# S5 tail rescheduled: final-state transposes moved ahead of the S5 output matmuls into the side PSUM banks, and the GELU low-part split moved from Vector to GpSimd

A Trainium2 kernel in raw Bass, reviewed for correctness before it was run.

## The reference

~~~python
import jax, jax.numpy as jnp
from jax import lax
import numpy as np
D_MODEL = 2048
BATCH = 1
SEQ = 256
DEPTH = 1
DEC_BATCH = 8
DEC_SEQ = 4
PAST_LEN = 2048
PAGE_SIZE = 128
SSM_EXPAND = 2
D_INNER = SSM_EXPAND * D_MODEL
HEAD_DIM = 64
SSM_HEADS = D_INNER // HEAD_DIM
N_GROUPS = 8
HEADS_PER_GROUP = SSM_HEADS // N_GROUPS
D_STATE = 128
CONV_WIDTH = 4
CONV_DIM = D_INNER + 2 * N_GROUPS * D_STATE
CHUNK = 128
S5_WIDTH = D_MODEL
S5_GROUP = 16
S5_GROUPS = S5_WIDTH // S5_GROUP
S5_STATE = 64
D_FF = ((8 * D_MODEL // 3 + 255) // 256) * 256
EPS = 1e-6
OFF_XBC = D_INNER
OFF_DT = OFF_XBC + CONV_DIM
OFF_U = OFF_DT + SSM_HEADS
OFF_GA = OFF_U + S5_WIDTH
OFF_GB = OFF_GA + D_MODEL
IN_DIM = OFF_GB + D_MODEL
kernel_name = 'hybrid_ssd_s5_gated_decoder_step'
def rms_norm(x, g):
    xf = x.astype(jnp.float32)
    y = xf * lax.rsqrt(jnp.mean(xf * xf, axis=-1, keepdims=True) + EPS)
    return (y * g.astype(jnp.float32)).astype(x.dtype)
def causal_conv(xbc, buf, w, b):
    L = xbc.shape[1]
    xfull = jnp.concatenate([buf.astype(xbc.dtype), xbc], axis=1)
    out = b
    for k in range(CONV_WIDTH):
        out = out + xfull[:, k:k + L] * w[k]
    return out, xfull[:, L:]
def ssd_chunked(x, dt, a, bm, cm, h0):
    bsz, L = x.shape[:2]
    q = min(CHUNK, L)
    nc = -(-L // q)
    pad = nc * q - L
    if pad:
        def padt(t):
            return jnp.pad(t, [(0, 0), (0, pad)] + [(0, 0)] * (t.ndim - 2))
        x, dt, bm, cm = padt(x), padt(dt), padt(bm), padt(cm)
    x = x.reshape(bsz, nc, q, N_GROUPS, HEADS_PER_GROUP, HEAD_DIM)
    dt = dt.reshape(bsz, nc, q, N_GROUPS, HEADS_PER_GROUP)
    bm = bm.reshape(bsz, nc, q, N_GROUPS, D_STATE)
    cm = cm.reshape(bsz, nc, q, N_GROUPS, D_STATE)
    acs = jnp.cumsum(dt * a.reshape(N_GROUPS, HEADS_PER_GROUP), axis=2)
    causal = jnp.tril(jnp.ones((q, q), bool))[:, :, None, None]
    seg = jnp.exp(jnp.where(causal, acs[:, :, :, None] - acs[:, :, None, :], -jnp.inf))
    xdt = x * dt[..., None]
    cb = jnp.einsum('bcqgn,bcsgn->bcqsg', cm, bm)
    y_diag = jnp.einsum('bcqsgj,bcsgjp->bcqgjp', cb[..., None] * seg, xdt)
    decay = jnp.exp(acs[:, :, -1:] - acs)
    states = jnp.einsum('bcsgn,bcsgjp->bcgjpn', bm, xdt * decay[..., None])
    chunk_decay = jnp.exp(acs[:, :, -1])
    def step(h, inp):
        s_c, d_c = inp
        return d_c[..., None, None] * h + s_c, h
    h_init = h0.reshape(bsz, N_GROUPS, HEADS_PER_GROUP, HEAD_DIM, D_STATE)
    h_final, h_prev = lax.scan(step, h_init, (jnp.moveaxis(states, 1, 0), jnp.moveaxis(chunk_decay, 1, 0)))
    h_prev = jnp.moveaxis(h_prev, 0, 1)
    y_off = jnp.einsum('bcqgn,bcgjpn->bcqgjp', cm, h_prev) * jnp.exp(acs)[..., None]
    y = (y_diag + y_off).reshape(bsz, nc * q, SSM_HEADS, HEAD_DIM)[:, :L]
    return y, h_final.reshape(bsz, SSM_HEADS, HEAD_DIM, D_STATE)
def s5_combine(e1, e2):
    ar1, ai1, br1, bi1 = e1
    ar2, ai2, br2, bi2 = e2
    ar = ar1 * ar2 - ai1 * ai2
    ai = ar1 * ai2 + ai1 * ar2
    br = ar2 * br1 - ai2 * bi1 + br2
    bi = ar2 * bi1 + ai2 * br1 + bi2
    return (ar, ai, br, bi)
def s5_branch(u, s_re0, s_im0, lam_re, lam_im, log_dt, b_re, b_im, c_re, c_im, d_skip, w_glu):
    f32 = jnp.float32
    bsz, L, _ = u.shape
    ug = u.astype(f32).reshape(bsz, L, S5_GROUPS, S5_GROUP)
    lr, li = lam_re.astype(f32), lam_im.astype(f32)
    step = jnp.exp(log_dt.astype(f32))[:, None]
    mag = jnp.exp(lr * step)
    ar, ai = mag * jnp.cos(li * step), mag * jnp.sin(li * step)
    den = lr * lr + li * li
    qr = ((ar - 1.0) * lr + ai * li) / den
    qi = (ai * lr - (ar - 1.0) * li) / den
    br, bi = b_re.astype(f32), b_im.astype(f32)
    bbar_re = qr[..., None] * br - qi[..., None] * bi
    bbar_im = qr[..., None] * bi + qi[..., None] * br
    bu_re = jnp.einsum('blgc,gnc->blgn', ug, bbar_re)
    bu_im = jnp.einsum('blgc,gnc->blgn', ug, bbar_im)
    a_re = jnp.broadcast_to(ar, (1, L, S5_GROUPS, S5_STATE))
    a_im = jnp.broadcast_to(ai, (1, L, S5_GROUPS, S5_STATE))
    acum_re, acum_im, s_re, s_im = lax.associative_scan(s5_combine, (a_re, a_im, bu_re, bu_im), axis=1)
    s0r = s_re0.astype(f32)[:, None]
    s0i = s_im0.astype(f32)[:, None]
    s_re = s_re + acum_re * s0r - acum_im * s0i
    s_im = s_im + acum_re * s0i + acum_im * s0r
    y = (jnp.einsum('blgn,gcn->blgc', s_re, c_re.astype(f32))
         - jnp.einsum('blgn,gcn->blgc', s_im, c_im.astype(f32)))
    y = y.reshape(bsz, L, S5_WIDTH) + d_skip.astype(f32) * u.astype(f32)
    v = jax.nn.gelu(y).astype(u.dtype) @ w_glu
    v1, v2 = jnp.split(v, 2, axis=-1)
    return v1 * jax.nn.sigmoid(v2), s_re[:, -1], s_im[:, -1]
def mixer(h, conv0, ssm0, s5r0, s5i0, lp):
    f32 = jnp.float32
    bsz, L, _ = h.shape
    proj = h @ lp['w_in']
    z = proj[..., :OFF_XBC]
    xbc = proj[..., OFF_XBC:OFF_DT]
    dt_raw = proj[..., OFF_DT:OFF_U]
    u = proj[..., OFF_U:OFF_GA]
    g_a = proj[..., OFF_GA:OFF_GB]
    g_b = proj[..., OFF_GB:]
    xbc, conv_new = causal_conv(xbc, conv0, lp['conv_w'], lp['conv_b'])
    xbc = jax.nn.silu(xbc)
    xs = xbc[..., :D_INNER].reshape(bsz, L, SSM_HEADS, HEAD_DIM).astype(f32)
    bm = xbc[..., D_INNER:D_INNER + N_GROUPS * D_STATE].reshape(bsz, L, N_GROUPS, D_STATE).astype(f32)
    cm = xbc[..., D_INNER + N_GROUPS * D_STATE:].reshape(bsz, L, N_GROUPS, D_STATE).astype(f32)
    dt = jax.nn.softplus(dt_raw.astype(f32) + lp['dt_bias'].astype(f32))
    a = -jnp.exp(lp['a_log'].astype(f32))
    y, ssm_new = ssd_chunked(xs, dt, a, bm, cm, ssm0.astype(f32))
    y = y + xs * lp['d_ssm'].astype(f32)[:, None]
    y = y.reshape(bsz, L, D_INNER) * jax.nn.silu(z.astype(f32))
    y_a = rms_norm(y, lp['norm_ssm']).astype(h.dtype) @ lp['w_ssm_out']
    y_b, s5r, s5i = s5_branch(u, s5r0, s5i0, lp['s5_lambda_re'], lp['s5_lambda_im'], lp['s5_log_dt'],
                              lp['s5_b_re'], lp['s5_b_im'], lp['s5_c_re'], lp['s5_c_im'], lp['s5_d'], lp['w_glu'])
    merged = jax.nn.sigmoid(g_a) * y_a + jax.nn.sigmoid(g_b) * y_b.astype(h.dtype)
    return merged @ lp['w_out'], ssm_new, conv_new, s5r, s5i
def swiglu(h, w_up, w_down):
    g, v = jnp.split(h @ w_up, 2, axis=-1)
    return (jax.nn.silu(g) * v) @ w_down
def trunk(x, ssm, conv, s5r, s5i, layers):
    new_ssm, new_conv, new_s5r, new_s5i = [], [], [], []
    for l in range(DEPTH):
        lp = layers[l]
        m, st_ssm, st_conv, st_r, st_i = mixer(rms_norm(x, lp['norm_mix_pre']), conv[l], ssm[l], s5r[l], s5i[l], lp)
        x = x + rms_norm(m, lp['norm_mix_post'])
        f = swiglu(rms_norm(x, lp['norm_ffn_pre']), lp['w_ffn_up'], lp['w_ffn_down'])
        x = x + rms_norm(f, lp['norm_ffn_post'])
        new_ssm.append(st_ssm)
        new_conv.append(st_conv)
        new_s5r.append(st_r)
        new_s5i.append(st_i)
    return x, jnp.stack(new_ssm), jnp.stack(new_conv), jnp.stack(new_s5r), jnp.stack(new_s5i)
def setup_inputs(seed: int = 0) -> dict:
    key = jax.random.key(seed)
    ks = iter(list(jax.random.split(key, 40)))
    f32 = jnp.float32
    def nrm(shape, scale):
        return scale * jax.random.normal(next(ks), shape, f32)
    def unif(shape, lo, hi):
        return jax.random.uniform(next(ks), shape, f32, lo, hi)
    dt0 = jnp.exp(unif((DEPTH, SSM_HEADS), float(np.log(1e-3)), float(np.log(1e-1))))
    lam_im = jnp.pi * jnp.arange(S5_STATE, dtype=f32)
    return {
        'x_prompt': nrm((BATCH, SEQ, D_MODEL), 1.0),
        'x_sample': nrm((DEC_BATCH, DEC_SEQ, D_MODEL), 1.0),
        'state_ssm': nrm((DEPTH, DEC_BATCH, SSM_HEADS, HEAD_DIM, D_STATE), 0.3),
        'state_conv': nrm((DEPTH, DEC_BATCH, CONV_WIDTH - 1, CONV_DIM), 1.0),
        'state_s5_re': nrm((DEPTH, DEC_BATCH, S5_GROUPS, S5_STATE), 0.3),
        'state_s5_im': nrm((DEPTH, DEC_BATCH, S5_GROUPS, S5_STATE), 0.3),
        'norm_mix_pre': 1.0 + nrm((DEPTH, D_MODEL), 0.02),
        'norm_mix_post': 1.0 + nrm((DEPTH, D_MODEL), 0.02),
        'norm_ffn_pre': 1.0 + nrm((DEPTH, D_MODEL), 0.02),
        'norm_ffn_post': 1.0 + nrm((DEPTH, D_MODEL), 0.02),
        'w_in': nrm((DEPTH, D_MODEL, IN_DIM), D_MODEL ** -0.5),
        'conv_w': nrm((DEPTH, CONV_WIDTH, CONV_DIM), CONV_WIDTH ** -0.5),
        'conv_b': nrm((DEPTH, CONV_DIM), 0.01),
        'dt_bias': dt0 + jnp.log(-jnp.expm1(-dt0)),
        'a_log': jnp.log(unif((DEPTH, SSM_HEADS), 1.0, 16.0)),
        'd_ssm': 1.0 + nrm((DEPTH, SSM_HEADS), 0.1),
        'norm_ssm': 1.0 + nrm((DEPTH, D_INNER), 0.02),
        'w_ssm_out': nrm((DEPTH, D_INNER, D_MODEL), D_INNER ** -0.5),
        's5_lambda_re': -0.5 + nrm((DEPTH, S5_GROUPS, S5_STATE), 0.01),
        's5_lambda_im': lam_im + nrm((DEPTH, S5_GROUPS, S5_STATE), 0.01),
        's5_log_dt': unif((DEPTH, S5_GROUPS), float(np.log(1e-3)), float(np.log(1e-1))),
        's5_b_re': nrm((DEPTH, S5_GROUPS, S5_STATE, S5_GROUP), (2 * S5_GROUP) ** -0.5),
        's5_b_im': nrm((DEPTH, S5_GROUPS, S5_STATE, S5_GROUP), (2 * S5_GROUP) ** -0.5),
        's5_c_re': nrm((DEPTH, S5_GROUPS, S5_GROUP, S5_STATE), (2 * S5_STATE) ** -0.5),
        's5_c_im': nrm((DEPTH, S5_GROUPS, S5_GROUP, S5_STATE), (2 * S5_STATE) ** -0.5),
        's5_d': nrm((DEPTH, S5_WIDTH), 0.5),
        'w_glu': nrm((DEPTH, S5_WIDTH, 2 * D_MODEL), S5_WIDTH ** -0.5),
        'w_out': nrm((DEPTH, D_MODEL, D_MODEL), D_MODEL ** -0.5),
        'w_ffn_up': nrm((DEPTH, D_MODEL, 2 * D_FF), D_MODEL ** -0.5),
        'w_ffn_down': nrm((DEPTH, D_FF, D_MODEL), D_FF ** -0.5),
    }
def reference(x_prompt, x_sample, state_ssm, state_conv, state_s5_re, state_s5_im,
              norm_mix_pre, norm_mix_post, norm_ffn_pre, norm_ffn_post,
              w_in, conv_w, conv_b, dt_bias, a_log, d_ssm, norm_ssm, w_ssm_out,
              s5_lambda_re, s5_lambda_im, s5_log_dt, s5_b_re, s5_b_im, s5_c_re, s5_c_im, s5_d, w_glu,
              w_out, w_ffn_up, w_ffn_down):
    layers = [dict(norm_mix_pre=norm_mix_pre[l], norm_mix_post=norm_mix_post[l],
                   norm_ffn_pre=norm_ffn_pre[l], norm_ffn_post=norm_ffn_post[l],
                   w_in=w_in[l], conv_w=conv_w[l], conv_b=conv_b[l], dt_bias=dt_bias[l],
                   a_log=a_log[l], d_ssm=d_ssm[l], norm_ssm=norm_ssm[l], w_ssm_out=w_ssm_out[l],
                   s5_lambda_re=s5_lambda_re[l], s5_lambda_im=s5_lambda_im[l], s5_log_dt=s5_log_dt[l],
                   s5_b_re=s5_b_re[l], s5_b_im=s5_b_im[l], s5_c_re=s5_c_re[l], s5_c_im=s5_c_im[l],
                   s5_d=s5_d[l], w_glu=w_glu[l], w_out=w_out[l],
                   w_ffn_up=w_ffn_up[l], w_ffn_down=w_ffn_down[l]) for l in range(DEPTH)]
    bp = x_prompt.shape[0]
    z_ssm = jnp.zeros((DEPTH, bp, SSM_HEADS, HEAD_DIM, D_STATE), jnp.float32)
    z_conv = jnp.zeros((DEPTH, bp, CONV_WIDTH - 1, CONV_DIM), x_prompt.dtype)
    z_s5 = jnp.zeros((DEPTH, bp, S5_GROUPS, S5_STATE), jnp.float32)
    y_prompt, ssm_p, conv_p, s5r_p, s5i_p = trunk(x_prompt, z_ssm, z_conv, z_s5, z_s5, layers)
    y_sample, ssm_s, conv_s, s5r_s, s5i_s = trunk(x_sample, state_ssm, state_conv, state_s5_re, state_s5_im, layers)
    return (y_prompt, y_sample, ssm_p, conv_p, s5r_p, s5i_p, ssm_s, conv_s, s5r_s, s5i_s)
_drawn_inputs = setup_inputs
def setup_inputs(seed=0):
    import zlib
    import numpy as np
    out = dict(_drawn_inputs(seed))
    spreads = {}
    factors = {'norm_mix_post': 3.461,
     'norm_ffn_pre': 3.351,
     'norm_ffn_post': 17.291,
     'conv_b': 3.58,
     'norm_ssm': 3.591,
     's5_lambda_re': 17.652,
     's5_c_re': 2.831,
     's5_c_im': 2.852}
    for name, (base, spread) in spreads.items():
        noise = np.random.default_rng([zlib.crc32(name.encode()), seed]).standard_normal(out[name].shape)
        drawn = base * np.exp(spread * noise) if base else spread * noise
        out[name] = __import__('jax').numpy.asarray(drawn.astype(out[name].dtype))
    for name, factor in factors.items():
        out[name] = (out[name] * factor).astype(out[name].dtype)
    return out
~~~

## The kernel before

This version passed the check below.

Parts that the change does not touch are left out, as marked.

~~~python
from contextlib import ExitStack
import numpy as np
import concourse.bass as bass
from concourse import mybir
F32 = mybir.dt.float32
F32R = mybir.dt.float32r
ALU = mybir.AluOpType
ACT = mybir.ActivationFunctionType
ds = bass.ds
P = 128
D_MODEL = 2048
SEQ = 256
DB = 8
DL = 4
T = SEQ + DB * DL
TOK = [(0, 128), (128, 128), (256, 32)]
D_INNER = 2 * D_MODEL
HD = 64
HEADS = D_INNER // HD
NG = 8
HG = HEADS // NG
NS = 128
CW = 4
CONV_DIM = D_INNER + 2 * NG * NS
# ... lines 25 to 27 left out
D_FF = 5632
EPS = 1e-6
OFF_XBC = D_INNER
OFF_B = OFF_XBC + D_INNER
OFF_DT = OFF_XBC + CONV_DIM
OFF_U = OFF_DT + HEADS
OFF_GA = OFF_U + D_MODEL
OFF_GB = OFF_GA + D_MODEL
KT = D_MODEL // P
RING = 4
LEAD = 3
SPL = 5
FT = D_FF // P
XR = 3 + SEQ + DB * (3 + DL)
XO = XR - 3
PAIRS = S5G // 2
NK = T // DL
PB = 8
TRIPLES = [(0, 3), (3, 3), (6, 2)]
TWO_PI_HI = 6.28125
TWO_PI_LO = float(2 * np.pi - 6.28125)
ROUND = 12582912.0
PI_IN = 3.1415925
GELU_C = float(np.sqrt(2 / np.pi))
GELU_A = 0.044715
# ... lines 53 to 55 left out
C_TAIL = C_IT1 + 28 * 7 + 40 - 28
C_GATE = C_TAIL + 8
C_GLU = C_GATE + 64
C_OUT = C_GLU + 64
C_UP = C_OUT + 32
C_DOWN = C_UP + 4 * FT
C_END = C_DOWN + 96
assert C_TAIL == 252 and C_END == 692
SHARED = {
# ... lines 65 to 82 left out
NAMES = ['x_prompt', 'x_sample', 'state_ssm', 'state_conv', 'state_s5_re', 'state_s5_im',
# ... lines 84 to 87 left out
OUTS = [('y_prompt', (1, SEQ, D_MODEL)), ('y_sample', (DB, DL, D_MODEL)),
# ... lines 89 to 100 left out
def build(nc, a, o):
# ... lines 102 to 107 left out
    xT_dram = nc.dram_tensor("xT_scratch", (P, KT * T), F32, kind="Internal").ap()
    x1_dram = nc.dram_tensor("x1_scratch", (P, KT * T), F32, kind="Internal").ap()
    u_dram = nc.dram_tensor("u_scratch", (D_MODEL, DL * NK), F32, kind="Internal").ap()
    y5_dram = nc.dram_tensor("y5_scratch", (D_MODEL, DL * NK), F32, kind="Internal").ap()
# ... lines 112 to 134 left out
    DT, DTA, ACS, DEC, CDEC = 0, 3, 6, 9, 12
# ... lines 136 to 251 left out
    with ExitStack() as ctx:
        acc = [ctx.enter_context(nc.psum_tensor(f"acc{i}", [P, 512], F32)) for i in range(4)]
        side = [ctx.enter_context(nc.psum_tensor(f"side{i}", [P, 512], F32)) for i in range(4)]
        s0, s1, s2, s3 = side
        sems = {}
        def sem(name):
            name, _ = SHARED.get(name, (name, 0))
            if name not in sems:
                sems[name] = ctx.enter_context(nc.semaphore(name))
# ... lines 261 to 291 left out
        def _(sp):
# ... lines 293 to 440 left out
            for q in range(4):
                sp.wait_ge(sem("s5_y_copied"), 4 * q + 4)
                if q == 3:
                    sp.wait_ge(*reach("ut_landed", 16))
                    sp.dma_start(ut5[:, 4:, :], u_tiles[:, 4:, :]).then_inc(sem("ut_landed"), 16)
                n = PAIRS // 4
                for g2 in range(2):
                    for j in range(4):
# ... lines 449 to 453 left out
                sp.dma_start(yt5[:, 4 * q:4 * q + 4, :], y5_dram.rearrange("(i p) t -> p i t", p=P)[:, 4 * q:4 * q + 4, :]).then_inc(sem("yt_landed"), 16)
            sp.wait_ge(*reach("fo_copied", 5))
            for k, (nm, nm2) in enumerate((('s5_re_prompt', 's5_re_sample'), ('s5_im_prompt', 's5_im_sample'))):
                sp.dma_start(o[nm][0, 0].rearrange("(p g) n -> p (g n)", g=2), fo5[:, k * 9, :]).then_inc(sem("s5_finals_stored"), 16)
                sp.dma_start(o[nm2][0].rearrange("b (p g) n -> p b (g n)", g=2), fo5[:, k * 9 + 1:k * 9 + 9, :]).then_inc(sem("s5_finals_stored"), 16)
            sp.wait_ge(sem("s5_finals_stored"), 64)
            with sp.Fori(0, 16) as k:
# ... lines 461 to 533 left out
                squares(g)
            pool.wait_ge(multiplied, C_GATE)
            pool.wait_ge(sem("y_split"), 4 * NG)
            groups_stored(pool)
            z = sem("s5_zeros")
            pool.memset(qbd[:, :, :, :], 0.0).then_inc(z, 1)
            pool.memset(sh5[:, :, :], 0.0).then_inc(z, 1)
            pool.memset(st5[:, :, :, 0:1], 0.0).then_inc(z, 1)
            pool.wait_ge(sem("c_ready"), 4)
            pool.memset(qbd2[:, :, :, :], 0.0).then_inc(z, 1)
            pool.wait_ge(z, 4)
            for k in range(3):
                n = 64 - 16 * (k + 1)
                for r in range(2):
                    v = sh5[:, k, r * 64:r * 64 + n]
                    pool.affine_select(out=v, in_=v, compare_op=ALU.not_equal, fill=1.0,
                                       base=-(r * 64 + 16 * (k + 1)), pattern=[[-1, n]],
                                       channel_multiplier=1).then_inc(z, 1)
            pool.wait_ge(sem("rstd_ready"), 1)
            pool.wait_ge(sem("ya_added"), 16 * NG)
            pool.tensor_tensor(ya[:, :, :], ya[:, :, :], bc(rstd[:, :], KT, 1), ALU.mult).then_inc(sem("ya_normed"), 1)
            pool.wait_ge(multiplied, C_GLU)
            for m in (obd, obd2, tbd):
                pool.memset(m[:, :, :, :], 0.0).then_inc(sem("s5_bd_zero"), 1)
        @block.scalar
        def _(act):
            copy = lambda out, in_, **k: nc.scalar.activation(out, in_, ACT.Copy, **k)
            pl = sem("params_landed")
            act.dma_start(vraw[0:96, 0, :], a['conv_w'][0, 0:2].rearrange("k (i p) -> (k i) p", p=P)).then_inc(pl, 16)
            act.dma_start(vraw[0:96, 1, :], a['conv_w'][0, 2:4].rearrange("k (i p) -> (k i) p", p=P)).then_inc(pl, 16)
            for k, nm in enumerate(('norm_mix_pre', 'norm_mix_post', 'norm_ffn_pre', 'norm_ffn_post')):
                act.dma_start(vraw[k * 16:(k + 1) * 16, 2, :], a[nm][0].rearrange("(i p) -> i p", p=P)).then_inc(pl, 16)
            act.dma_start(vraw[64:112, 2, :], a['conv_b'][0].rearrange("(i p) -> i p", p=P)).then_inc(pl, 16)
            act.dma_start(vraw[0:32, 3, :], a['norm_ssm'][0].rearrange("(i p) -> i p", p=P)).then_inc(pl, 16)
            act.dma_start(vraw[32:48, 3, :], a['s5_d'][0].rearrange("(i p) -> i p", p=P)).then_inc(pl, 16)
            for k, nm in enumerate(('dt_bias', 'a_log', 'd_ssm')):
                act.dma_start(rowv[:, k, :], a[nm].to_broadcast([P, HEADS])).then_inc(pl, 16)
            act.wait_ge(sem("x_landed"), 48)
            for c, (t0, n) in enumerate(TOK):
                wait(act, "x_squared", c)
                nc.scalar.activation(x_sq[0:n, :], xnat[0:n, c, :], ACT.Square, accum_out=sx[0:n, c:c + 1]).then_inc(sem("x_squared"), 1)
            act.wait_ge(sem("x_squared"), 3)
            act.wait_ge(sem("masks_made"), 20)
            nc.scalar.activation(sx[:, 0:2], sx[:, 0:2], ACT.Sqrt, scale=1.0 / D_MODEL, bias=eps1[:, 0:1]).then_inc(sem("x_rms"), 1)
            nc.scalar.activation(sx[0:32, 2:3], sx[0:32, 2:3], ACT.Sqrt, scale=1.0 / D_MODEL, bias=eps1[0:32, 0:1]).then_inc(sem("x_rms"), 1)
            act.wait_ge(sem("x_rstd_spread"), 1)
            copy(rstd[:, :], s3[:, 0:T]).then_inc(sem("rstd_copied"), 1)
            for i in range(KT):
                act.wait_ge(sem("x_turned"), i + 1)
                if i >= 3:
                    act.wait_ge(xT_stored[i % 3], 16 * (i // 3))
                    act.wait_ge(sem("h_scaled"), i - 2)
                copy(xts[:, i % 3, :], acc[i % 4][:, 0:T]).then_inc(sem("xT_copied"), 1)
                act.wait_ge(sem("xT_copied"), i + 1)
                act.dma_start(xT_dram[:, i * T:(i + 1) * T], xts[:, i % 3, :]).then_inc(xT_stored[i % 3], 16)
                if i:
                    act.wait_ge(sem("h_scaled"), i)
                    copy(h_hi[:, i - 1, :], hf[:, (i - 1) % 3, :]).then_inc(sem("h_rounded"), 1)
            act.wait_ge(sem("h_scaled"), KT)
            copy(h_hi[:, KT - 1, :], hf[:, (KT - 1) % 3, :]).then_inc(sem("h_rounded"), 1)
            def split(c, q, slot, n=1024):
                act.wait_ge(landed[slot], q * 32 + 32)
# ... lines 596 to 691 left out
            act.wait_ge(multiplied, 4)
            copy(dtT[:, :], acc[0][0:HEADS, 0:T]).then_inc(sem("dt_copied"), 1)
            act.wait_ge(sem("dt_biased"), 1)
            nc.scalar.activation(dw[:, 1, :], dw[:, 0, :], ACT.Abs).then_inc(sem("dt_act"), 1)
# ... lines 696 to 716 left out
            def u_copy(k, m):
# ... lines 718 to 720 left out
                copy(uo[:, m, :].rearrange("p (j k) -> p j k", j=DL),
                     acc[2 * ((7 + 8 + k) % 2) + m][:, 0:T].rearrange("p (k j) -> p j k", j=DL)).then_inc(sem("u_ready"), 1)
            for t in range(40):
                split_at(7, t)
# ... lines 725 to 739 left out
            act.wait_ge(*reach("lam_turned", 1))
            copy(lam[:, :, :], s0[:, 0:3 * PAIRS].rearrange("p (k g) -> p k g", k=3)).then_inc(sem("lam_ready"), 1)
            act.wait_ge(*reach("lam_ready", 1))
            nc.scalar.activation(pr5[:, 0, :], lam[:, 2, :], ACT.Exp).then_inc(sem("s5_step"), 1)
# ... lines 744 to 757 left out
            def s5_pass1(i):
# ... lines 759 to 763 left out
                for m, (p0, n) in enumerate(TRIPLES):
                    act.wait_ge(sem("p_product"), i * 3 + (m + 1))
                    src = acc[m][:, 0:2 * n * NK].rearrange("p (g c k) -> p c g k", c=2, k=NK)
                    copy(st5[:, :, ds(i * PB + p0, n), 1:64], src[:, :, :, 0:63])
                    copy(en5[:, :, ds(i * PB + p0, n), :], src[:, :, :, 63:72]).then_inc(sem("p_copied"), 1)
# ... lines 769 to 773 left out
            def gate(k, b, lead=4):
                for t in range(lead):
                    splits(k, C_GATE, t)
                for m in range(2):
                    act.wait_ge(multiplied, k * 4 + (C_GATE + 4))
                    wait(act, "gate_done", k * 2 + (m - 1))
                    nc.scalar.activation(gth[:, m, :], acc[2 * ((113 + b) % 2) + m][:, 0:T], ACT.Tanh, scale=0.5).then_inc(sem("gate_tanh"), 1)
            gate(0, 0)
            gate(1, 1)
# ... lines 783 to 785 left out
            gate(14, 0)
            gate(15, 1, lead=1)
            for k in range(3):
                for h in range(2):
                    act.wait_ge(sem("t_shifted"), 2 * k + h + 1)
                    copy(tt5[:, 2 - k, 32 * h:32 * h + 32, :], (acc[h])[:, :].rearrange("p (g c) -> p g c", c=S5C)).then_inc(sem("t_ready"), 1)
            act.wait_ge(sem("t_ready"), 6)
            act.wait_ge(sem("gs_ready"), 8)
            copy(tt5[:, 3, :, :], gs5[:, :, :]).then_inc(sem("t_ready"), 1)
            act.wait_ge(sem("t_ready"), 7)
            act.wait_ge(*reach("s5_bd_zero", 3))
            def t_block(i, b):
                wait(act, "y5_product", i * 2 - 2)
                for g2 in range(2):
                    r = slice(64 * g2, 64 * g2 + 64)
                    for j in range(DL):
                        last = copy(tbd[r, b, :, 64 * g2 + 16 * j:64 * g2 + 16 * j + 16], tt5[r, j, ds(i * PB, PB), :])
                last.then_inc(sem("tbd_ready"), 1)
            def y_out(i, b):
                for h in range(2):
                    act.wait_ge(sem("y5_product"), i * 2 + (h + 1))
                    copy(u2[:, ds(i * PB + 4 * h, 4), :], acc[2 * b + h][:, 0:4 * NK].rearrange("p (g k) -> p g k", k=NK)).then_inc(sem("s5_y_copied"), 1)
            t_block(0, 0)
            t_block(1, 1)
            y_out(0, 0)
            with act.Fori(1, 4) as i:
                t_block(i * 2, 0)
                y_out(i * 2 - 1, 1)
                t_block(i * 2 + 1, 1)
                y_out(i * 2, 0)
            y_out(7, 1)
            for n in range(5):
                act.wait_ge(*reach("s5_finals_turned", n + 1))
                m = 4 if n < 4 else 2
                copy(fo5[:, 4 * n:4 * n + m, :], acc[n % 4][0:PAIRS, 0:m * P].rearrange("p (b n) -> p b n", n=P)).then_inc(sem("fo_copied"), 1)
            for i in range(KT + 2):
                if i < KT:
                    act.wait_ge(*reach("gelu_y", i + 1))
                    wait(act, "gelu_arg", i - 1)
                    nc.scalar.activation(gsq[:, i % 2, :], yt5[:, i, :], ACT.Square).then_inc(sem("gelu_squared"), 1)
                if 1 <= i <= KT:
                    act.wait_ge(*reach("gelu_arg", i))
                    nc.scalar.activation(gar[:, (i - 1) % 2, :], gar[:, (i - 1) % 2, :], ACT.Tanh, scale=GELU_C * GELU_A).then_inc(sem("gelu_tanh"), 1)
                if i >= 2:
                    act.wait_ge(*reach("gelu_out", i - 1))
                    copy(h_hi[:, i - 2, :], gou[:, (i - 2) % 2, :]).then_inc(sem("v_rounded"), 1)
            for c in range(LEAD):
                split(C_GLU + c, C_GLU // 4, c)
            def glu(k, b):
                for t in range(4):
                    splits(k, C_GLU, t)
                act.wait_ge(multiplied, k * 4 + (C_GLU + 4))
                wait(act, "merged", k - 1)
                nc.scalar.activation(gl[:, b, 0, :], acc[2 * ((129 + b) % 2) + 1][:, 0:T], ACT.Tanh, scale=0.25).then_inc(sem("glu_tanh"), 1)
                act.wait_ge(*reach("glu_summed", k + 1))
                copy(mg_hi[:, ds(k, 1), :].rearrange("p o t -> p (o t)"), gl[:, b, 1, :]).then_inc(sem("glu_rounded"), 1)
            glu(0, 0)
            glu(1, 1)
            with act.Fori(1, 8) as i:
                glu(i * 2, 0)
                glu(i * 2 + 1, 1)
            def squared(k, b, c_last, s_sq, s_sum, sq, base_og):
                for m in range(2):
                    act.wait_ge(multiplied, c_last + 1)
                    wait(act, s_sum, k * 2 + (m - 1))
                    nc.scalar.activation(sq[:, m, :], acc[2 * ((base_og + b) % 2) + m][:, 0:T], ACT.Square).then_inc(sem(s_sq), 1)
            def proj(k, b):
                for t in range(4):
# ... lines 854 to 866 left out
            for i in range(KT):
                act.wait_ge(*reach("h2_scaled", i + 1))
                copy(h_hi[:, i, :], msq[:, i % 3, :]).then_inc(sem("h2_rounded"), 1)
            def up(k, b, last=False):
                for t in range(4):
                    splits(k, C_UP, t)
                act.wait_ge(multiplied, k * 4 + (C_UP + 4))
                wait(act, "f_split", k - 1)
                nc.scalar.activation(fg[:, b, 0, :], acc[2 * ((153 + b) % 2)][:, 0:T], ACT.Tanh, scale=0.5).then_inc(sem("f_tanh"), 1)
                act.wait_ge(*reach("f_out", k + 1))
                copy(f_hi[:, ds(k, 1), :].rearrange("p o t -> p (o t)"), fg[:, b, 1, :]).then_inc(sem("f_rounded"), 1)
# ... lines 878 to 899 left out
            for c, (t0, n) in enumerate(TOK):
                for j in range(4):
                    act.wait_ge(sem("out_turned"), 4 * c + j + 1)
                    copy(on[0:n, c, j * 512:(j + 1) * 512], side[j][0:n, :]).then_inc(sem("out_rows"), 1)
        @block.vector
        def _(dve):
            tt, stt, ts = dve.tensor_tensor, dve.scalar_tensor_tensor, dve.tensor_scalar
            def split(c, slot, n=1024):
                dve.wait_ge(hi_ready, c + 1)
                tt(w_lo[:, slot, 0:n], raw[:, slot, 0:n], w_hi[:, slot, 0:n].bitcast(F32), ALU.subtract).then_inc(lo_ready, 1)
            def split_at(g, t):
                split(chunk_at(g, t) + LEAD, (t + LEAD) % 4)
# ... lines 912 to 924 left out
            for i in range(KT + 1):
# ... lines 926 to 930 left out
                if i >= 1:
                    dve.wait_ge(sem("h_scaled"), i)
                    dve.wait_ge(sem("h_rounded"), i)
                    tt(h_lo[:, i - 1, :], hf[:, (i - 1) % 3, :], h_hi[:, i - 1, :].bitcast(F32), ALU.subtract).then_inc(sem("h_ready"), 1)
            def conv_taps(k, n):
                b = k % 2
# ... lines 937 to 962 left out
            def ya_add(og, m, c_last, pair):
                dve.wait_ge(multiplied, c_last + 1)
                v = ya[:, 2 * og + m, :]
                tt(v, acc[2 * pair + m][:, 0:T], v, ALU.add).then_inc(sem("ya_added"), 1)
            def clamp(c, g):
                n, w = TOK[c][1], TOK[c][1]
# ... lines 969 to 995 left out
            def side_work(t, g, par, ssd, conv):
                n = g + 1
                if ssd:
# ... lines 999 to 1078 left out
                    if t == 25:
                        for i in range(4):
                            dve.wait_ge(sem("y_rounded"), g * 4 + (i + 1))
                            stt(y_lo[:, i, :], yb[:, i, :], gnv[:, 0, i:i + 1], y_hi[:, i, :].bitcast(F32),
                                ALU.mult, ALU.subtract).then_inc(sem("y_split"), 1)
                    if not (isinstance(g, int) and g == 0) and 1 <= t < 9:
                        og = t - 1
# ... lines 1086 to 1183 left out
            link(ts(pr(4), pr(4), ROUND, None, ALU.add))
            link(ts(pr(4), pr(4), ROUND, None, ALU.subtract))
            link(stt(pr(5), pr(4), -TWO_PI_HI, pr(2), ALU.mult, ALU.add))
            link(stt(pr(5), pr(4), -TWO_PI_LO, pr(5), ALU.mult, ALU.add))
# ... lines 1188 to 1196 left out
            link(dve.reciprocal(pr(11), pr(11)))
            link(stt(pr(12), ar, 1.0, lr, ALU.subtract, ALU.mult))
            link(tt(pr(0), ai, li, ALU.mult))
            link(tt(pr(12), pr(12), pr(0), ALU.add))
            link(tt(pr(12), pr(12), pr(11), ALU.mult))
            link(stt(pr(13), ar, 1.0, li, ALU.subtract, ALU.mult))
            link(tt(pr(0), ai, lr, ALU.mult))
            link(tt(pr(13), pr(0), pr(13), ALU.subtract))
            link(tt(pr(13), pr(13), pr(11), ALU.mult))
            link(dve.memset(pq5[:, 0, 3, :], 1.0))
# ... lines 1207 to 1209 left out
            for k, (x, y) in ((1, (0, 0)), (2, (1, 0)), (3, (1, 1))):
                xr, xi, yr, yi = po5[:, 0, x, :], po5[:, 1, x, :], po5[:, 0, y, :], po5[:, 1, y, :]
                link(tt(pr(0), xr, yr, ALU.mult))
                link(tt(pr(1), xi, yi, ALU.mult))
                link(tt(po5[:, 0, k, :], pr(0), pr(1), ALU.subtract))
                link(tt(pr(0), xr, yi, ALU.mult))
                link(tt(pr(1), xi, yr, ALU.mult))
# ... lines 1217 to 1229 left out
            link(tt(t3, br, qi, ALU.mult))
            link(tt(br, t0, t1, ALU.subtract))
            tt(bi, t2, t3, ALU.add).then_inc(sem("bbar_ready"), 1)
            dve.wait_ge(*reach("bbar_ready", 1))
# ... lines 1234 to 1253 left out
            def q_block(i, b):
                wait(dve, "g_product", i - 1)
                block_diag(i, (qbd, qbd2)[b], tm5, bb5, pq5, ALU.subtract, ALU.add, "q")
                if not (isinstance(i, int) and i == 0):
                    gs_copy(i - 1)
# ... lines 1259 to 1310 left out
            dve.wait_ge(multiplied, C_GLU)
            dve.wait_ge(sem("scan_stepped"), 63)
            f9 = lambda v: v.rearrange("p g b -> p b g")
            tmf = tmo[:, :, :].rearrange("p k n -> p (k n)")[:, 0:9 * PAIRS].rearrange("p (b g) -> p b g", b=9)
            a4i = bc(po5[:, 1, 3, :], 9, 1)
            a4rr = bc(po5[:, 0, 3, :], 9, 1)
            sre, sim = f9(st5[:, 0, :, 63:72]), f9(st5[:, 1, :, 63:72])
            for part, (x, y, op) in enumerate(((sre, sim, ALU.subtract), (sim, sre, ALU.add))):
                link(tt(fin5[:, part], x, a4rr, ALU.mult))
                link(tt(tmf, y, a4i, ALU.mult))
                link(tt(fin5[:, part], fin5[:, part], tmf, op))
                link(tt(fin5[:, part], fin5[:, part], f9(en5[:, part]), ALU.add))
            dve.drain().then_inc(sem("s5_scanned"), 1)
            def o_block(i, b):
                wait(dve, "y5_product", i * 2 - 2)
                block_diag(i, (obd, obd2)[b], tmo, ct5, po5, ALU.add, ALU.subtract, "o")
            dve.wait_ge(*reach("s5_bd_zero", 3))
            o_block(0, 0)
            o_block(1, 1)
            with dve.Fori(1, 4) as i:
                o_block(i * 2, 0)
                o_block(i * 2 + 1, 1)
            dve.wait_ge(*reach("ut_landed", 16))
            js = lambda v: v.rearrange("p (j k) -> p j k", j=DL)
            for i in range(KT + 3):
                if i < KT:
                    dve.wait_ge(sem("yt_landed"), 16 * (i // 4 + 1))
                    if i == 4:
                        dve.wait_ge(*reach("ut_landed", 32))
                    stt(yt5[:, i, :], (ut4 if i < 4 else ut5)[:, i, :], vec[:, V_D5 + i:V_D5 + i + 1], yt5[:, i, :], ALU.mult, ALU.add).then_inc(sem("gelu_y"), 1)
                if 1 <= i <= KT:
                    k = i - 1
                    dve.wait_ge(*reach("gelu_y", i))
                    dve.wait_ge(*reach("gelu_squared", i))
                    wait(dve, "gelu_out", i - 2)
                    stt(gar[:, k % 2, :], gsq[:, k % 2, :], 1 / GELU_A, yt5[:, k, :], ALU.add, ALU.mult).then_inc(sem("gelu_arg"), 1)
                if 2 <= i <= KT + 1:
                    k = i - 2
                    dve.wait_ge(*reach("gelu_tanh", i - 1))
                    wait(dve, "v_ready", i - 3)
                    stt(gou[:, k % 2, :].rearrange("p (k j) -> p j k", j=DL), js(gar[:, k % 2, :]), 1.0,
                        js(yt5[:, k, :]), ALU.add, ALU.mult).then_inc(sem("gelu_out"), 1)
                if i >= 3:
                    k = i - 3
                    dve.wait_ge(*reach("gelu_out", i - 2))
                    dve.wait_ge(*reach("v_rounded", i - 2))
                    tt(h_lo[:, k, :], gou[:, k % 2, :], h_hi[:, k, :].bitcast(F32), ALU.subtract).then_inc(sem("v_ready"), 1)
            for c in range(LEAD):
                split(C_GLU + c, c)
            def glu(k, b):
                for t in range(4):
                    splits(k, C_GLU, t)
                v = gl[:, b, 1, :]
                dve.wait_ge(*reach("glu_tanh", k + 1))
                stt(v, gl[:, b, 0, :], 1.0, acc[2 * ((129 + b) % 2)][:, 0:T], ALU.add, ALU.mult).then_inc(freed, 1)
                dve.wait_ge(freed, k + 1)
                tt(v, v, tile(sgb, k), ALU.mult).then_inc(sem("glu_gated"), 1)
                dve.wait_ge(*reach("glu_gated", k + 1))
                tt(v, v, tile(ya, k), ALU.add).then_inc(sem("glu_summed"), 1)
                dve.wait_ge(*reach("glu_summed", k + 1))
                dve.wait_ge(*reach("glu_rounded", k + 1))
                tt(tile(mg_lo, k), v, tile(mg_hi, k).bitcast(F32), ALU.subtract).then_inc(sem("merged"), 1)
            with dve.Fori(0, 8) as i:
                glu(i * 2, 0)
                glu(i * 2 + 1, 1)
            dve.memset(sst[:, :], 0.0).then_inc(sem("sst_zero"), 1)
            def summed(k, b, s_sq, s_sum, sq, dst, base_og):
                for m in range(2):
                    dve.wait_ge(*reach(s_sq, k * 2 + (m + 1)))
                    dve.tensor_copy(tile(dst, k * 2 + m), acc[2 * ((base_og + b) % 2) + m][:, 0:T]).then_inc(sem(s_sum + "_copied"), 1)
                    wait(dve, s_sum, k * 2 + m)
                    tt(sst[:, :], sst[:, :], sq[:, m, :], ALU.add).then_inc(sem(s_sum), 1)
# ... lines 1383 to 1406 left out
            for i in range(KT + 1):
# ... lines 1408 to 1411 left out
                if i >= 1:
                    dve.wait_ge(*reach("h2_scaled", i))
                    dve.wait_ge(*reach("h2_rounded", i))
                    tt(h_lo[:, i - 1, :], msq[:, (i - 1) % 3, :], h_hi[:, i - 1, :].bitcast(F32), ALU.subtract).then_inc(sem("h2_ready"), 1)
            def up(k, b):
                for t in range(4):
# ... lines 1418 to 1420 left out
                dve.wait_ge(*reach("f_tanh", k + 1))
                stt(v, fg[:, b, 0, :], 1.0, acc[2 * pair][:, 0:T], ALU.add, ALU.mult).then_inc(sem("f_silu"), 1)
                dve.wait_ge(*reach("f_silu", k + 1))
                tt(v, v, acc[2 * pair + 1][:, 0:T], ALU.mult).then_inc(sem("f_out"), 1)
                dve.wait_ge(*reach("f_out", k + 1))
                dve.tensor_copy(sx2[:, 1:2], eps1[:, 0:1]).then_inc(freed, 1)
                dve.wait_ge(*reach("f_rounded", k + 1))
                tt(tile(f_lo, k), v, tile(f_hi, k).bitcast(F32), ALU.subtract).then_inc(sem("f_split"), 1)
            dve.wait_ge(sem("x1_stored"), 16)
            with dve.Fori(0, FT // 2) as i:
# ... lines 1431 to 1457 left out
        def _(pe):
            mm = pe.matmul
            one = dict(start=True, stop=True)
            def turn(out, in_):
                k = in_.shape[0]
                return pe.transpose(out, in_, ident[0:k, 0:k])
            def chunk(c, slot, pair, xh, xl, tiles, first, last, width=2 * P):
                pe.wait_ge(lo_ready, c + 1)
                n = len(tiles)
                for i, kt in enumerate(tiles):
                    for m in range(width // P):
                        o_ = acc[2 * pair + m][:, 0:T]
                        at_ = i * width + m * P
                        wh, wl = w_hi[:, slot, at_:at_ + P], w_lo[:, slot, at_:at_ + P]
# ... lines 1472 to 1477 left out
            for src, n, col in ((2, 112, 0), (0, 96, 112), (1, 96, 208), (3, 48, 304)):
                last = turn(s0[:, col:col + n], vraw[0:n, src, :])
            last.then_inc(sem("vec_turned"), 1)
            pe.wait_ge(sem("x_rstd"), 2)
# ... lines 1482 to 1484 left out
            for i in range(KT):
                if i >= 4:
                    pe.wait_ge(sem("xT_copied"), i - 3)
                for c, (t0, n) in enumerate(TOK):
                    last = turn(acc[i % 4][:, t0:t0 + n], xnat[0:n, c, i * P:(i + 1) * P])
                last.then_inc(sem("x_turned"), 1)
            def history(n):
# ... lines 1492 to 1498 left out
            for c in range(4):
                chunk(c, c, 0, h_hi, h_lo, range(4 * c, 4 * c + 4), c == 0, c == 3, width=P)
            pe.wait_ge(sem("dt_copied"), 1)
            for c, (t0, n) in enumerate(TOK):
                last = turn(s1[0:n, c * HEADS:(c + 1) * HEADS], dtT[:, t0:t0 + n])
            last.then_inc(sem("dt_turned"), 1)
            def running_sums():
# ... lines 1506 to 1553 left out
            def side_work(t, g, par, ssd, conv):
# ... lines 1555 to 1643 left out
                if conv:
# ... lines 1645 to 1647 left out
                    if t == 25:
# ... lines 1649 to 1652 left out
                        for k in range(6):
                            bank = s2 if k < 4 else s3
                            last = turn(bank[0:27, (k % 4) * P:(k % 4 + 1) * P], cnew[:, k, :])
                        last.then_inc(sem("conv_rows_turned"), 1)
            def group_chunk(t, g, par):
# ... lines 1658 to 1660 left out
                kc = t % 4
                chunk(chunk_at(g, t), kc, (par + l) % 2, h_hi, h_lo, range(4 * kc, 4 * kc + 4), kc == 0, kc == 3)
            def g2_chunk(t, g, par):
                freed_for(t, g)
# ... lines 1665 to 1711 left out
            for k in range(3):
                last = turn(s0[:, k * PAIRS:(k + 1) * PAIRS], ln5[:, k, :])
            last.then_inc(sem("lam_turned"), 1)
            pe.wait_ge(sem("s5_params_landed"), 16 * 34)
            for k in range(2):
                for b in range(8):
                    if k == 1 and b % 4 == 0:
                        pe.wait_ge(sem("c_ready"), b // 4 + 1)
                    last = turn((s2 if b < 4 else s3)[:, (b % 4) * P:(b % 4 + 1) * P], cn5[:, k, b, :])
                    if b % 4 == 3:
                        last.then_inc(sem("c_turned"), 1)
            pe.wait_ge(sem("s5_states_landed"), 32)
            pe.wait_ge(*reach("lam_ready", 1))
            for k in range(2):
                for b in range(DB):
                    last = turn((s0 if k == 0 else s1)[:, b * PAIRS:(b + 1) * PAIRS], sn5[:, k, b, :])
                last.then_inc(sem("s5_states_turned"), 1)
            pe.wait_ge(sem("ya_added"), 16 * NG)
# ... lines 1730 to 1732 left out
            def s5_pass1(i, b):
                q = (qbd, qbd2)[b]
                for k in range(2):
                    pe.wait_ge(sem("q_matrices"), i * 2 + (k + 1))
                    for p in range(PB):
                        last = turn(turned[k][p // 4][:, (p % 4) * P:(p % 4 + 1) * P], q[:, k, p, :])
                    last.then_inc(sem("q_turned"), 1)
                wait(pe, "gs_ready", i)
# ... lines 1741 to 1747 left out
                for m, (p0, n) in enumerate(TRIPLES):
                    wait(pe, "p_copied", i * 3 + (m - 2))
                    for p in range(p0, p0 + n):
                        for k in range(2):
                            at_ = (2 * (p - p0) + k) * NK
                            last = mm(acc[m][:, at_:at_ + NK], pw5[:, k, p, :],
                                      u2[:, ds(i * PB + p, 1), :].rearrange("x o c -> x (o c)"), **one)
                    last.then_inc(sem("p_product"), 1)
# ... lines 1756 to 1758 left out
                s5_pass1(i * 2, 0)
                s5_pass1(i * 2 + 1, 1)
            pe.wait_ge(sem("p_copied"), 24)
            def gate(k, b):
                if isinstance(k, int) and k < 2:
                    pe.wait_ge(sem("ya_added"), 126 + 2 * k)
                else:
                    pe.wait_ge(*reach("gate_done", k * 2 - 2))
                outgroup(k, C_GATE, (113 + b) % 2, h_hi, h_lo)
            gate(0, 0)
            gate(1, 1)
            with pe.Fori(1, 8) as i:
                gate(i * 2, 0)
                gate(i * 2 + 1, 1)
            pe.wait_ge(*reach("gate_done", 32))
            pe.wait_ge(sem("gs_ready"), 8)
            pe.wait_ge(sem("p_copied"), 24)
            for k in range(3):
                for h in range(2):
                    wait(pe, "t_ready", 2 * k + h - 1)
                    mm(acc[h][:, :], sh5[:, k, :], gs5[:, 32 * h:32 * h + 32, :].rearrange("p g c -> p (g c)"),
                       **one).then_inc(sem("t_shifted"), 1)
            pe.wait_ge(sem("t_ready"), 7)
            pe.wait_ge(*reach("s5_scanned", 1))
            def s5_out(i, b):
                q = (obd, obd2)[b]
                pe.wait_ge(sem("tbd_ready"), i + 1)
                pe.wait_ge(sem("o_matrices"), i * 2 + 2)
                for p in range(PB):
                    if p % 4 == 0:
                        wait(pe, "s5_y_copied", i * 2 + (p // 4 - 3))
                    v = acc[2 * b + p // 4][:, (p % 4) * NK:(p % 4 + 1) * NK]
                    pair = ds(i * PB + p, 1)
                    mm(v, tbd[:, b, p, :], u2[:, pair, :].rearrange("x o c -> x (o c)"), start=True, stop=False)
                    mm(v, q[:, 0, p, :], st5[:, 0, pair, :].rearrange("x o c -> x (o c)"), start=False, stop=False)
                    last = mm(v, q[:, 1, p, :], st5[:, 1, pair, :].rearrange("x o c -> x (o c)"), start=False, stop=True)
                    if p % 4 == 3:
                        last.then_inc(sem("y5_product"), 1)
            s5_out(0, 0)
            s5_out(1, 1)
            with pe.Fori(1, 4) as i:
                s5_out(i * 2, 0)
                s5_out(i * 2 + 1, 1)
            pe.wait_ge(sem("s5_y_copied"), 16)
            for n in range(5):
                if n == 4:
                    pe.wait_ge(*reach("fo_copied", 1))
                for m in range(4 if n < 4 else 2):
                    k, b = (4 * n + m) // 9, (4 * n + m) % 9
                    last = turn(acc[n % 4][0:PAIRS, m * P:(m + 1) * P], fin5[:, k, b, :])
                last.then_inc(sem("s5_finals_turned"), 1)
            pe.wait_ge(*reach("v_ready", KT))
            pe.wait_ge(*reach("fo_copied", 5))
            def glu(k, b):
                wait(pe, "acc_freed", k - 1)
                outgroup(k, C_GLU, (129 + b) % 2, h_hi, h_lo)
            glu(0, 0)
            glu(1, 1)
            with pe.Fori(1, 8) as i:
                glu(i * 2, 0)
                glu(i * 2 + 1, 1)
            def proj(k, b, ready=None):
                pe.wait_ge(freed, k + 15)
                outgroup(k, C_OUT, (145 + b) % 2, mg_hi, mg_lo, ready)
            proj(0, 0, "merged")
            proj(1, 1)
            with pe.Fori(1, 4) as i:
                proj(i * 2, 0)
                proj(i * 2 + 1, 1)
            pe.wait_ge(*reach("m_summed", 16))
            sum_squares()
            pe.wait_ge(sem("rms_ready"), 2)
            for i in range(KT):
                pe.wait_ge(sem("x1_squared"), i + 1)
                last = mm(s0[:, 0:T], ones[:, :], msq[:, i % 2, :], start=i == 0, stop=i == KT - 1)
                last.then_inc(sem("x1_summed"), 1)
            def up(k, b, ready=None):
                pe.wait_ge(freed, k + 23)
                outgroup(k, C_UP, (153 + b) % 2, h_hi, h_lo, ready)
            up(0, 0, "h2_ready")
            up(1, 1)
# ... lines 1840 to 1858 left out
            for c, (t0, n) in enumerate(TOK):
                for j in range(4):
# ... lines 1861 to 1864 left out
                    for i in range(4):
                        last = turn(side[j][0:n, i * P:(i + 1) * P], x1r[:, 4 * j + i, t0:t0 + n])
                    last.then_inc(sem("out_turned"), 1)
def kernel(**inputs):
# ... lines 1869 to 1873 left out
    for name in NAMES:
        x = _np.ascontiguousarray(inputs[name])
        arrays[f"in_{name}_dram"] = x
        a[name] = nc.dram_tensor(f"in_{name}_dram", x.shape, mybir.dt.from_np(x.dtype), kind="ExternalInput").ap()
    for name, shape in OUTS:
        o[name] = nc.dram_tensor(f"out_{name}_dram", shape, F32, kind="ExternalOutput").ap()
# ... lines 1880 to 1883 left out
~~~

## The change

The change takes two pieces of work off the critical path between the S5 output stage and the GLU projection. The final-state transposes now run as soon as the scan is done, in the idle `side` banks, so that they no longer wait for every S5 output to be copied out of `acc`. The residual `h_lo = gou - h_hi` of the GELU output moves to GpSimd, which is idle there, so that Vector has one operation fewer per tile. Semaphore names and counts stay as they were.

~~~diff
--- before.py
+++ after.py
@@ -554,8 +554,12 @@
             pool.tensor_tensor(ya[:, :, :], ya[:, :, :], bc(rstd[:, :], KT, 1), ALU.mult).then_inc(sem("ya_normed"), 1)
             pool.wait_ge(multiplied, C_GLU)
             for m in (obd, obd2, tbd):
                 pool.memset(m[:, :, :, :], 0.0).then_inc(sem("s5_bd_zero"), 1)
+            for i in range(KT):
+                pool.wait_ge(*reach("gelu_out", i + 1))
+                pool.wait_ge(*reach("v_rounded", i + 1))
+                pool.tensor_tensor(h_lo[:, i, :], gou[:, i % 2, :], h_hi[:, i, :].bitcast(F32), ALU.subtract).then_inc(sem("v_ready"), 1)
         @block.scalar
         def _(act):
             copy = lambda out, in_, **k: nc.scalar.activation(out, in_, ACT.Copy, **k)
             pl = sem("params_landed")
@@ -806,19 +810,19 @@
                     act.wait_ge(sem("y5_product"), i * 2 + (h + 1))
                     copy(u2[:, ds(i * PB + 4 * h, 4), :], acc[2 * b + h][:, 0:4 * NK].rearrange("p (g k) -> p g k", k=NK)).then_inc(sem("s5_y_copied"), 1)
             t_block(0, 0)
             t_block(1, 1)
+            for n in range(5):
+                act.wait_ge(*reach("s5_finals_turned", n + 1))
+                m = 4 if n < 4 else 2
+                copy(fo5[:, 4 * n:4 * n + m, :], side[n % 4][0:PAIRS, 0:m * P].rearrange("p (b n) -> p b n", n=P)).then_inc(sem("fo_copied"), 1)
             y_out(0, 0)
             with act.Fori(1, 4) as i:
                 t_block(i * 2, 0)
                 y_out(i * 2 - 1, 1)
                 t_block(i * 2 + 1, 1)
                 y_out(i * 2, 0)
             y_out(7, 1)
-            for n in range(5):
-                act.wait_ge(*reach("s5_finals_turned", n + 1))
-                m = 4 if n < 4 else 2
-                copy(fo5[:, 4 * n:4 * n + m, :], acc[n % 4][0:PAIRS, 0:m * P].rearrange("p (b n) -> p b n", n=P)).then_inc(sem("fo_copied"), 1)
             for i in range(KT + 2):
                 if i < KT:
                     act.wait_ge(*reach("gelu_y", i + 1))
                     wait(act, "gelu_arg", i - 1)
@@ -1331,9 +1335,9 @@
                 o_block(i * 2, 0)
                 o_block(i * 2 + 1, 1)
             dve.wait_ge(*reach("ut_landed", 16))
             js = lambda v: v.rearrange("p (j k) -> p j k", j=DL)
-            for i in range(KT + 3):
+            for i in range(KT + 2):
                 if i < KT:
                     dve.wait_ge(sem("yt_landed"), 16 * (i // 4 + 1))
                     if i == 4:
                         dve.wait_ge(*reach("ut_landed", 32))
@@ -1349,13 +1353,8 @@
                     dve.wait_ge(*reach("gelu_tanh", i - 1))
                     wait(dve, "v_ready", i - 3)
                     stt(gou[:, k % 2, :].rearrange("p (k j) -> p j k", j=DL), js(gar[:, k % 2, :]), 1.0,
                         js(yt5[:, k, :]), ALU.add, ALU.mult).then_inc(sem("gelu_out"), 1)
-                if i >= 3:
-                    k = i - 3
-                    dve.wait_ge(*reach("gelu_out", i - 2))
-                    dve.wait_ge(*reach("v_rounded", i - 2))
-                    tt(h_lo[:, k, :], gou[:, k % 2, :], h_hi[:, k, :].bitcast(F32), ALU.subtract).then_inc(sem("v_ready"), 1)
             for c in range(LEAD):
                 split(C_GLU + c, c)
             def glu(k, b):
                 for t in range(4):
@@ -1779,8 +1778,15 @@
                     mm(acc[h][:, :], sh5[:, k, :], gs5[:, 32 * h:32 * h + 32, :].rearrange("p g c -> p (g c)"),
                        **one).then_inc(sem("t_shifted"), 1)
             pe.wait_ge(sem("t_ready"), 7)
             pe.wait_ge(*reach("s5_scanned", 1))
+            for n in range(5):
+                if n == 4:
+                    pe.wait_ge(*reach("fo_copied", 1))
+                for m in range(4 if n < 4 else 2):
+                    k, b = (4 * n + m) // 9, (4 * n + m) % 9
+                    last = turn(side[n % 4][0:PAIRS, m * P:(m + 1) * P], fin5[:, k, b, :])
+                last.then_inc(sem("s5_finals_turned"), 1)
             def s5_out(i, b):
                 q = (obd, obd2)[b]
                 pe.wait_ge(sem("tbd_ready"), i + 1)
                 pe.wait_ge(sem("o_matrices"), i * 2 + 2)
@@ -1798,16 +1804,8 @@
             s5_out(1, 1)
             with pe.Fori(1, 4) as i:
                 s5_out(i * 2, 0)
                 s5_out(i * 2 + 1, 1)
-            pe.wait_ge(sem("s5_y_copied"), 16)
-            for n in range(5):
-                if n == 4:
-                    pe.wait_ge(*reach("fo_copied", 1))
-                for m in range(4 if n < 4 else 2):
-                    k, b = (4 * n + m) // 9, (4 * n + m) % 9
-                    last = turn(acc[n % 4][0:PAIRS, m * P:(m + 1) * P], fin5[:, k, b, :])
-                last.then_inc(sem("s5_finals_turned"), 1)
             pe.wait_ge(*reach("v_ready", KT))
             pe.wait_ge(*reach("fo_copied", 5))
             def glu(k, b):
                 wait(pe, "acc_freed", k - 1)
~~~

## The check

The check is the build for the chip, then a run in the instruction-level simulator with its race detector on. The run must end, and the outputs must be finite and agree with the reference within bounds. The ways it can end:

A. it passes
B. a data race: two accesses to the same memory (SBUF, PSUM or DRAM) that nothing orders, a PSUM bank conflict among them
C. a semaphore race: a wait that different increments can meet, or an increment or clear that is not ordered with a wait and can change what the wait sees
D. deadlock or hang: instructions wait on each other for ever, whether the build finds the cycle, the simulator stops, or the run times out
E. NaN or inf turns up in an output or on the way
F. wrong values: finite, but they differ from the reference by more than the check allows
G. a read of memory that was never written or still holds another tile's data, or an access out of bounds
H. the build refuses the kernel: no space, an operand or instruction that the hardware rules do not allow, or a check of the builder such as low-precision accumulation
I. the chip stops the program with an error

## The review, before the run

**Final-state transposes, PE to ACT.** PE now writes `side[n % 4]` right after `pe.wait_ge(*reach("s5_scanned", 1))`.
- `fin5` is complete: Vector issues `dve.drain().then_inc(sem("s5_scanned"), 1)` after its last write.
- The last visible users of the side banks are the `turned[k]` transposes of `s5_pass1`. PE has since waited for `p_copied` 24 and `gs_ready` 8, and its pass-1 products need the copies taken from those banks. Gates and shifts use `acc`.
- `n = 4` returns to `side[0]` and waits for `fo_copied` 1. The other four writes go to distinct banks.
- Later users of `s0` come after PE's retained `reach("fo_copied", 5)`.

**Deadlock.** ACT reaches the copies after `t_block(0, 0)` and `t_block(1, 1)`. These need `t_ready` 7 and `s5_bd_zero` 3, and their `y5_product` waits are for -2 and 0. PE gives `s5_finals_turned` 1 to 4 without ACT's copies, ACT gives `fo_copied` 1, and PE finishes `n = 4`. `s5_out(0, 0)` then runs and feeds `y_out(0, 0)`. There is no cycle.

**Removed `pe.wait_ge(sem("s5_y_copied"), 16)`.** It also kept GLU matmuls off `acc` while ACT still read it. The order survives transitively. SP waits for `4 * q + 4` = 16 before the last `yt5` load, and Vector waits for `yt_landed` 64 for tiles 12 to 15. Those lead to `gelu_out` 16, Pool's `v_ready` 16, and PE's `reach("v_ready", KT)`.

**GELU split on Pool.** Sixteen trips give sixteen `v_ready` increments, equal to PE's wait.
- Trip `i` waits for `gelu_out` i+1 and `v_rounded` i+1, so both inputs are complete.
- `gou` has two slots. Before writing tile k, Vector waits for `v_ready` k-1, so Pool has finished tile k-2. Pool had itself waited for ACT's rounding of that tile, which covers ACT's read too.
- The Vector loop shrinks to `KT + 2`; its last trip, i = 17, makes tile 15. Nothing is lost.
- Walking the first trips: tile 2 of `gou` needs `v_ready` 1, which needs `gelu_out` 1 and `v_rounded` 1. ACT provides the latter in its trip 2 after `gelu_arg` 2. No cycle.
- Old gate reads of `h_lo` are finished: Pool passed `multiplied` at `C_GLU`.
- The later Vector write of `h_lo` for the FFN follows PE's GLU work and therefore Pool's writes.
- All operands are in SBUF, which GpSimd can reach, and the subtraction is the same arithmetic. `h_lo` is probably float32r; Pool writing that type is a small build risk.

**Semaphore sharing.** `SHARED` maps several names onto one counter with a base, and its table is not shown. Moving `s5_finals_turned` and `fo_copied` earlier is safe if their bases count prologue increments. It would hang if they sat on top of `y5_product`, `tbd_ready` or `s5_y_copied`. `v_ready` now comes from Pool, but any earlier increments on its counter would be ordered through `gelu_out`.

**Least trusted place: the storage of `fo5`.** It was written only after all S5 outputs were copied. It is now written while `st5`, `u2`, `tt5`, `obd`, `obd2` and `tbd` are live. It takes 18 × 128 × 4 = 9216 bytes per partition. SBUF is tight, and the late load of `ut5` at `q == 3` suggests that regions are overlaid. If `fo5` lies over one of those buffers, ACT's copies race with PE or Vector. The allocation is not shown; no visible line puts `fo5` over a live buffer, and none rules it out.

**Other checks.** The `fo5` indexing is unchanged, four blocks per bank and two in the last. SP still waits for `fo_copied` 5 before storing.

Every visible ordering closes; the remaining doubt is the unshown layout and counter table.

Chances: A 0.69, B 0.15, C 0.03, D 0.05, E 0.01, F 0.02, G 0.01, H 0.04, I 0.00.

Forecast: A

## The result

The version passed the check.

## Which parts matter

Each of these was run through the same check:

- the change without its part at lines 558 to 558 (from `@block.scalar`) of the kernel before: deadlocked ("DeadlockException: Deadlock detected! / simulate(): machine quiescent with 8 timeline(s) still parked — deadlock: /   core 0 I-15829: parked on SemWait { wait: SyncWait { sync_type: semaphore, id: 220, ant_name: Some("h_ready"), wait_mode: sem_ge_imm, wait_value: Some(32), wait_reg: None }, receive_overhead_ns: 12 }")
- the change without its part at lines 1353 to 1357 (from `if i >= 3:`) of the kernel before: failed with a data race ("RaceCondition: Single-core race (core 0) / WRITE(h_lo_69) without proper synchronization with prior op WRITE(h_lo_69) which is DVE instruction #2263, but this WRITE is only synchronized with DVE instructions through #2259. / Prior Instruction I-8324 : DVE TensorTensor wait:S[h_rounded]>=17 out=[dt.float32r@h_lo_69_set:[[4608, 128], [1, 288]]] in=[dt.float32@gou_140_set:[[576, 128], [1, 288]], dt.float32@h_hi_68_set:[[4608, 128], [1, 288]]] op=AluOpType.subtract  update:S[h_ready]++1")
- the change without its part at lines 1783 to 1809 (from `def s5_out(i, b):`) of the kernel before: deadlocked ("DeadlockException: Deadlock detected! / simulate(): machine quiescent with 12 timeline(s) still parked — deadlock: /   core 0 I-1660: parked on SemWait { wait: SyncWait { sync_type: semaphore, id: 139, ant_name: Some("s5_y_copied"), wait_mode: sem_ge_imm, wait_value: Some(4), wait_reg: None }, receive_overhead_ns: 0 }")

## Why

The version passed build, simulator and race detector. Three runs with a part left out show that Pool's new loop and the removal of Vector's split must go together, and that ACT's copies cannot move without PE's transposes.

**The split on Pool.** Without the Pool loop the run deadlocked, with a wait for `h_ready` to reach 32. The Vector loop that built the first `h_lo` raises `h_ready` once per tile, 16 times. So `v_ready` appears to share that counter with base 16, and PE's `pe.wait_ge(*reach("v_ready", KT))` asks for 16 + 16. The tool names no engine for the parked wait. In the changed version Pool supplies exactly the second 16. They cannot run ahead of Vector's 16, since each Pool trip first waits for `gelu_out`, which Vector raises after that loop.

With the Pool loop added and Vector's own split kept, the run failed with a race: two writes of `h_lo`, the prior one on DVE, with `wait:S[h_rounded]>=17`. That is 16 + 1, Vector's split of tile 0 in trip i = 3. The tool does not name the engine of the other write; by the code it is Pool's. The split must therefore leave Vector when it enters Pool.

**Reuse of `gou`.** It has two slots. Before tile k = i - 2, Vector keeps `wait(dve, "v_ready", i - 3)`, so `v_ready` k - 1 and tile k - 2 split. Pool had itself waited for `reach("v_rounded", i + 1)`, so ACT's read of that slot is over too. Without the `v_rounded` wait Pool could read `h_hi` before ACT had written it (not run).

**Order of the final-state transposes.** ACT now waits for `s5_finals_turned` after `t_block(1, 1)` and before `y_out(0, 0)`. PE now transposes before `s5_out(0, 0)`. The run with PE's part left in its old place deadlocked. In code order, ACT has raised `tbd_ready` twice and stops at its first wait for `s5_finals_turned`. PE runs `s5_out(0, 0)` and `s5_out(1, 1)`, then needs `tbd_ready` 3 in `s5_out(2, 0)`. That comes from `t_block(2, 0)`, which lies after ACT's wait, while the transposes ACT wants lie after PE's loop. The printed wait for `s5_y_copied` 4 fits SP at q = 0, because `y_out` never ran.

**The side banks.** Transposes n = 0 to 3 fill four distinct banks, and n = 4 returns to `side[0]` after `pe.wait_ge(*reach("fo_copied", 1))`. ACT supplies that after n = 0 without needing n = 4. Dropping that wait would let PE overwrite `side[0]` under ACT's copy (not run). `fin5` is complete, because PE first waits for `reach("s5_scanned", 1)`, raised by Vector's drain.

**The removed `pe.wait_ge(sem("s5_y_copied"), 16)`.** It also kept the GLU matmuls off `acc` until ACT had copied it out. The order now runs further round: SP waits for 16 before its q = 3 load, Vector waits for `yt_landed` 64 for tiles 12 to 15, and from there it goes through `gelu_y`, `gelu_out` and Pool's `v_ready` to PE. Had PE's `v_ready` wait been for 10 or fewer, this chain would no longer cover the last `y_out` (not run). A second order is visible: `chunk` on PE waits for `lo_ready`, and Vector runs `split(C_GLU + c, c)` only after its GELU loop; that `outgroup` goes through `chunk` is not printed.

**Not settled.** No run isolates the removed wait. Where `fo5` lies is not printed; the pass shows only that its earlier writes raised no reported race. The remaining bases in `SHARED` are likewise known only through the pass.

## On a chip

The pass says nothing about whether the move saves time on a chip: the Trainium skill's GPSIMD Engine Reference measures a two-input GpSimd operation at about twice Vector's time, and its SBUF page says that a Vector instruction with two SBUF inputs and a GpSimd instruction that reads SBUF block each other. Whether Pool's float32r subtraction gives the same bits as Vector's on silicon rests on nothing shown.

## The review in hindsight

The forecast was right. The deciding step was the walk over both engines in code order, "PE gives `s5_finals_turned` 1 to 4 without ACT's copies", followed by PE finishing n = 4 before `s5_out(0, 0)`. The run with PE's part left in its old place confirms that this order carries the weight.

The count "Sixteen trips give sixteen `v_ready` increments, equal to PE's wait" is borne out by the deadlock on `h_ready` 32. So is the guess that earlier increments might sit on the `v_ready` counter: it appears to start from 16, and `gelu_out`, which Vector raises after those increments, orders the two engines as the review said.

The transitive chain that replaces the removed `s5_y_copied` wait was worked out with the right numbers, though no run isolates it. The doubt about where `fo5` lies was fair given an unprinted layout, and the pass reported no race there.

## What to carry to other kernels

When a consumer moves to an earlier point on one engine, check that its producer on the other engine moves too, and walk both engines in code order: here the consumer ahead of an unmoved producer deadlocked. When work moves to another engine, check that the old copy is gone and the increments still add up to the wait, including any base of a shared counter. Leaving the old copy in gave a write race, and leaving the new copy out gave a wait that was never met.
